# A change to a kernel

A Trainium2 kernel in raw Bass. Each change is traced through the code before it is run; then its result is given, and at the end why.

## The inputs

From the reference program:

~~~python
D_MODEL = 1024
BATCH = 1
SEQ = 256
DEPTH = 1
SC_WIDTH = D_MODEL // 4
SC_GROUPS = 4
SC_KERNEL = 3
SB_HEAD_DIM = 64
SB_HEADS = (D_MODEL // 4) // SB_HEAD_DIM
SB_WIDTH = SB_HEADS * SB_HEAD_DIM
SB_BLOCK = 128
SSM_INNER = D_MODEL // 2
SSM_HEAD_DIM = 64
SSM_HEADS = SSM_INNER // SSM_HEAD_DIM
SSM_GROUPS = 2
SSM_STATE = 64
SSM_CONV = 4
SSM_CHUNK = 256
SSM_CONV_DIM = SSM_INNER + 2 * SSM_GROUPS * SSM_STATE
N_BRANCH = 3
FFN_HIDDEN = -(-8 * D_MODEL // (3 * 256)) * 256
NORM_EPS = 1e-6
N_MOD = 6
PROJ_SIZES = (SC_WIDTH, SC_WIDTH, SC_WIDTH,
              SB_WIDTH, SB_WIDTH, SB_WIDTH,
              SSM_INNER, SSM_CONV_DIM, SSM_HEADS,
              D_MODEL, D_MODEL, D_MODEL)
IN_PROJ = sum(PROJ_SIZES)
MIX_WIDTH = D_MODEL
ATTN_WIDTH = MIX_WIDTH // 2
POOL_WIDTH = MIX_WIDTH - ATTN_WIDTH
N_HEADS = 8
HEAD_DIM = ATTN_WIDTH // N_HEADS
DILATED_BRANCHES = ((128, 1), (512, 4), (2048, 16))
MAX_SPAN = 2048
Q_BLOCK = 128
POOL_WINDOWS = (2, 4, 8, 16)
def setup_inputs(seed=0):
    out = dict(first_inputs(seed))
    for name, value in second_inputs(seed + 1).items():
        if name != "x":
            out[name + "_2"] = value
    return out
def setup_inputs(seed=0):
    import zlib
    import numpy as np
    out = dict(_drawn_inputs(seed))
    spreads = {}
    factors = {'ssm_conv_b': 8.0,
     'ssm_d': 6.394,
     'ssm_norm_w': 4.662,
     'b_ada_2': 5.412,
     'norm1_g_2': 5.341,
     'pool_scale_2': 3.599,
     'norm2_g_2': 3.697}
    for name, (base, spread) in spreads.items():
        noise = np.random.default_rng([zlib.crc32(name.encode()), seed]).standard_normal(out[name].shape)
        drawn = base * np.exp(spread * noise) if base else spread * noise
        out[name] = __import__('jax').numpy.asarray(drawn.astype(out[name].dtype))
    for name, factor in factors.items():
        out[name] = (out[name] * factor).astype(out[name].dtype)
    return out
~~~

## The kernel

This version passes the check below. Parts that the changes do not touch are left out, as marked.

~~~python
from collections import deque
from contextlib import ExitStack
import numpy as np
import concourse.bass as bass
from concourse import mybir
ALU = mybir.AluOpType
ACT = mybir.ActivationFunctionType
F32 = mybir.dt.float32
F32R = mybir.dt.float32r
U32 = mybir.dt.uint32
X = mybir.AxisListType.X
P = 128
D = 1024
# ... lines 14 to 18 left out
FB = 22
PAIRS = FB // 2
# ... lines 21 to 65 left out
for _name, _n in (("c", 8), ("c2", 8), ("mod_b", 96), ("g_pre_mix", 8), ("g_pre_ffn", 8), ("g_post_mix", 8),
                  ("g_post_ffn", 8), ("norm1", 8), ("norm2", 8), ("ssm_b", 6), ("ssm_w", 24), ("sc_w", 6),
                  ("ssm_norm", 4), ("pool_scale", 4), ("ssm_d", 4), ("dt_b", 8), ("a_log", 8),
                  ("ident", P), ("tri", P), ("ones", P), ("suffix", P), ("w_dt", 64),
# ... lines 70 to 75 left out
def build(nc, stream, mod_w, small, x, band, final_g, experts, out):
    with ExitStack() as ctx:
# ... lines 78 to 107 left out
        diag = sb("diag", D)
# ... lines 109 to 116 left out
        ps = ctx.enter_context(nc.psum_tensor("ps", [P, 8, 512], F32))
        BM, BX = 2, 7
# ... lines 119 to 125 left out
        def c_(name, a=0, b=None):
            lo, hi = SMALL[name]
            return sm[:, lo + a:(hi if b is None else lo + b)]
# ... lines 129 to 141 left out
        def early_bank(j):
            return (BM, BX, BM, BM)[j]
# ... lines 144 to 183 left out
        diag2 = mod_sum[:, 4 * T:4 * T + D]
# ... lines 185 to 192 left out
        final_row = diag[:, :]
# ... lines 194 to 216 left out
        gated, x_half, x_sq, x_mean, x_root = sem("gated"), sem("x_half"), sem("x_sq"), sem("x_mean"), sem("x_root")
# ... lines 218 to 220 left out
        diag_ready, row_mm, row_ready = sem("diag_ready"), sem("row_mm"), sem("row_ready")
# ... lines 222 to 234 left out
        silu_done, hid_ready, hid_step = sem("silu_done"), sem("hid_ready"), sem("hid_step")
# ... lines 236 to 324 left out
        @block.tensor
        def _(pe):
            mm = nc.tensor.matmul
            def arrived(kind, j):
                u = AT[kind, j]
                if kind == "wq":
                    pe.wait_ge(query_in[j], 16)
                    return query_w[j]
                if (kind, j) == ("wo2", 2):
                    pe.wait_ge(wo2_in, 16)
                    return spare[:, :]
                pe.wait_ge(w_in[u % RING], 16 * (u // RING + 1))
                return slot[u % RING]
            def mod_sum_over_partitions(m, columns=None):
                for b in range(2):
                    if m < MOD_EARLY and not columns:
                        at = 8 * (m % 2) + 2 * (m // 2) + b
                        o = ps[:, early_bank(m // 2), at:at + 1]
                    else:
                        o = columns[b] if columns else ps[:, BM, 2 * m + b:2 * m + b + 1]
                    at = T * sum_place(m) + b * P
                    last = mm(o, mod_sum[:, at:at + P], c_("ones", 0, 1),
                              start=True, stop=True)
                last.then_inc(mod_used, 1)
            def mod_units(*ms):
                for m in ms:
                    pe.wait_ge(mod_summed, m + 1)
                    if m in MOD_READS:
                        pe.wait_ge(mod_read, MOD_EARLY // 2 + MOD_READS.index(m))
                    elif m in (4, 6):
                        pe.wait_ge(mod_read, (1, 3)[m // 2 - 2])
                    mod_sum_over_partitions(m)
            def gemm_T(w, bank, rhs, new=None):
                for b in range(2):
                    for k in range(KC):
                        if new is not None and b == 0:
                            hT_chunk(new, k)
                        at = (b * KC + k) * P
                        last = mm(ps[:, bank, b * T:(b + 1) * T], w[:, at:at + P], rhs[:, k, :],
                                  start=(k == 0), stop=(k == KC - 1))
                return last
            def parts(kind, j):
                u = AT[kind, j]
                pe.wait_ge(lo_dve, u - SPLIT0 + 1)
                pe.wait_ge(lo_pool, u - SPLIT0 + 1)
                return w_hi[u % RING], w_lo[u % RING]
            def mm3(o, lhs, rhs, start, stop, **kw):
                mm(o, lhs[1], rhs[0], start=start, stop=False, **kw)
                mm(o, lhs[0], rhs[1], start=False, stop=False, **kw)
                return mm(o, lhs[0], rhs[0], start=False, stop=stop, **kw)
            hT_parts = (hT_h, hT_l)
            def gemm3_T(w, bank):
                for b in range(2):
                    for k in range(KC):
                        at = (b * KC + k) * P
                        last = mm3(ps[:, bank, b * T:(b + 1) * T], [v[:, at:at + P] for v in w],
                                   [v[:, k, :] for v in hT_parts], k == 0, k == KC - 1)
                return last
            evacs = [0]
            def bank_free():
                n = evacs[0]
                evacs[0] += 1
                if n >= 2:
                    pe.wait_ge(evac, n - 1)
                return n % 2
            def proj_T(kind, j):
                w = arrived(kind, j)
                gemm_T(w, bank_free(), hT).then_inc(unit_done, 1)
            def transposes(n):
                for t in range(NT):
                    pe.wait_ge(xn_ready, NT * n + t + 1)
                    for k in range(KC):
                        last = nc.tensor.transpose(ps[:, B3 + k // 2, (k % 2) * T + t * P:(k % 2) * T + (t + 1) * P],
                                                   xn[:, t, k * P:(k + 1) * P], c_("ident"))
                        if t == NT - 1 and k % 2:
                            last.then_inc(x_T, 1)
            def hT_chunk(n, k):
                if n == 0:
                    pe.wait_ge(hT_act, k + 1)
                elif k >= 4:
# ... lines 405 to 415 stand in the diff
                    broadcast_half(n, h)
            def wide(kind, j, lhs):
                w = arrived(kind, j)
                bank = B3 + 2 * (j // 2)
                for t in range(NT):
                    for k in range(4):
                        kk = 4 * (j % 2) + k
                        last = mm(ps[:, bank + t, :], lhs[:, kk, t * P:(t + 1) * P], w[:, 512 * k:512 * k + 512],
                                  start=(kk == 0), stop=(kk == KC - 1))
                last.then_inc(unit_done, 1)
            pe.wait_ge(small_in, 16)
            mod_units(0, 1)
            transposes(0)
            def xbc_part(j, *ks):
                w = arrived("xbc", j)
                for b in range(2):
                    for k in ks:
                        pe.wait_ge(hT_act, k + 1)
                        at = (b * KC + k) * P
                        last = mm(ps[:, (0, 1, BX)[j], b * T:(b + 1) * T], w[:, at:at + P], hT[:, k, :],
                                  start=(k == 0 and b == 0), stop=(k == KC - 1), skip_group_check=True)
                if KC - 1 in ks:
                    last.then_inc(unit_done, 1)
            xbc_part(0, 0, 1)
            mod_units(2, 3)
            xbc_part(0, 2, 3)
            mod_units(4, 5)
            xbc_part(1, 0, 1, 2, 3)
            xbc_part(0, 4, 5)
            xbc_part(1, 4, 5)
            mod_units(6, 7)
            pe.wait_ge(mod_read, 2)
            xbc_part(2, 0, 1)
            xbc_part(0, 6, 7)
            xbc_part(1, 6, 7)
            xbc_part(2, 2, 3, 4, 5, 6, 7)
            evacs[0] = 3
            proj_T("sc", 0)
            pe.wait_ge(evac, 3)
            for t in range(NT):
                for k in range(KC):
                    last = mm(ps[:, BX, 8 * t:8 * t + 8], hT[:, k, t * P:(t + 1) * P],
                              c_("w_dt", 8 * k, 8 * k + 8), start=(k == 0), stop=(k == KC - 1))
            last.then_inc(dt_mm, 1)
            for j in range(1, 3):
                proj_T("sc", j)
            for j in range(2):
                proj_T("qk", j)
            w = arrived("v", 0)
            bank = bank_free()
            for t in range(NT):
                for k in range(KC):
                    last = mm(ps[:, bank, t * T:(t + 1) * T], hT[:, k, t * P:(t + 1) * P], w[:, k * T:(k + 1) * T],
                              start=(k == 0), stop=(k == KC - 1))
            last.then_inc(unit_done, 1)
            def sb_scores(h, part, stop):
                r = slice(64 * (h % 2), 64 * (h % 2) + 64)
                q, k = qk[r, h // 2, :], qk[r, 2 + h // 2, :]
                if part == 0:
                    return mm(ps[:, B3 + h, 0:T], k[:, 0:P], q[:, :], start=True, stop=stop)
                return mm(ps[:, B3 + h, T:T + P], k[:, P:T], q[:, P:T], start=True, stop=stop)
            pe.wait_ge(evac, 8)
            for h in range(4):
                sb_scores(h, 0, True)
                last = sb_scores(h, 1, True)
            last.then_inc(sb_z, 1)
            for j in range(2):
                proj_T("z", j)
            for j in range(12):
                proj_T("gl", j)
                if j == 3:
                    mod_units(*range(8, 12))
                if j == 2:
                    pe.wait_ge(sb_lk, 1)
                    for h in range(4):
                        sb_scores(h, 0, False)
                        mm(ps[:, B3 + h, P:T], c_("ones"), sbl[:, h, T:T + P], start=False, stop=False)
                        mm(ps[:, B3 + h, 0:T], c_("suffix"), sbl[:, h, 0:T], start=False, stop=True)
                        sb_scores(h, 1, False)
                        last = mm(ps[:, B3 + h, T:T + P], c_("suffix"), sbl[:, h, T:T + P], start=False, stop=True)
                    last.then_inc(sb_sum, 1)
                if j == 4:
                    for t in range(NT):
# ... lines 499 to 501 left out
                        for b in range(4):
                            last = nc.tensor.transpose(ps[:, BX, b * P:(b + 1) * P], xbc[:, b, t * P:(t + 1) * P],
                                                       c_("ident"))
                        last.then_inc(xs_T, 1)
                if j == 5:
                    pe.wait_ge(a_ready, 1)
                    pe.wait_ge(x_tok_ready, NT)
                    acs = ps[:, BX, 0:16]
                    mm(acs[:, 0:8], c_("tri"), dtb[:, 16:24], start=True, stop=True)
                    mm(acs[:, 8:16], c_("ones"), dtb[:, 16:24], start=True, stop=False)
                    mm(acs[:, 8:16], c_("tri"), dtb[:, 24:32], start=False, stop=True).then_inc(acs_col_mm, 1)
                if j == 6:
# ... lines 514 to 516 left out
                    for h in range(4):
                        r = slice(64 * (h % 2), 64 * (h % 2) + 64)
                        o = ps[r, BX, (h // 2) * T:(h // 2) * T + T]
# ... lines 520 to 549 left out
                if j == 9:
                    pe.wait_ge(ysq_ready, 1)
                    pe.wait_ge(sb_y, 1)
                    for g in range(2):
                        for b in range(2):
                            last = mm(ps[:, BX, g * T:(g + 1) * T], c_("ones"), ysq[:, 2 * g + b, :], start=(b == 0),
                                      stop=(b == 1))
                    last.then_inc(ysum_mm, 1)
            mod_units(*range(16, 20))
            pe.wait_ge(ya_ready, 1)
            pe.wait_ge(yc_ready, 1)
            for j in range(4):
                if j == 1:
                    pe.wait_ge(yms, 1)
                    pe.wait_ge(evac, 23)
                if j >= 2:
                    pe.wait_ge(merged, j - 1)
                w = arrived("br", j)
                banks = (3, 4, 5) if j % 2 == 0 else (6, 7, 0)
                at = 0
                for n, (y, kc) in enumerate(((ya, 2), (yb, 2), (yc, 4))):
                    for b in range(2):
                        for k in range(kc):
                            last = mm(ps[:, banks[n], b * T:(b + 1) * T], w[:, at:at + P], y[:, k, :],
                                      start=(k == 0), stop=(k == kc - 1))
                            at += P
                last.then_inc(unit_done, 1)
            pe.wait_ge(merged, 4)
            for j in range(2):
                wide("wo", j, mT)
                broadcast_half(0, j)
            wo_rest = [arrived("wo", j) for j in (2, 3)]
            for t in range(NT):
                for j in range(2):
                    for k in range(4):
                        kk = 4 * j + k
                        last = mm(ps[:, B3 + 2 + t, :], mT[:, kk, t * P:(t + 1) * P],
                                  wo_rest[j][:, 512 * k:512 * k + 512], start=(kk == 0), stop=(kk == KC - 1))
                    if t == 1:
                        last.then_inc(unit_done, 1)
                if t == 0:
                    last.then_inc(y_tile, 1)
            def tile_transposes(n, t):
                pe.wait_ge(xn_ready, NT * n + t + 1)
                for k in range(KC):
                    last = nc.tensor.transpose(ps[:, B3 + t + 2 * (k // 4), (k % 4) * P:(k % 4 + 1) * P],
                                               xn[:, t, k * P:(k + 1) * P], c_("ident"))
                    if t == 1 and k % 4 == 3:
                        last.then_inc(x_T, 2)
            tile_transposes(1, 0)
            mod_units(*range(20, 24))
            tile_transposes(1, 1)
            def gate_up(j, bank):
                gemm3_T(parts("gu", j), bank).then_inc(unit_done, 1)
            def down(w, first, final):
                for a in range(2):
                    for b in range(2):
                        f, t = (b, a) if final else (a, b)
                        for n in range(2):
                            cols_f = slice(f * D + 512 * n, f * D + 512 * n + 512)
                            last = mm3(ps[:, B3 + 2 * n + t, :],
                                       [v[:, f, t * P:(t + 1) * P] for v in (hid_h, hid_l)],
                                       [v[:, cols_f] for v in w], first and f == 0, final and f == 1,
                                       skip_group_check=True)
                    if final and a == 0:
                        last.then_inc(y_tile, 1)
                last.then_inc(unit_done, 1)
            def first_two(kind, new):
                both = (parts(kind, 0), parts(kind, 1))
                for k in (0, 4, 1, 5, 2, 6, 3, 7):
                    hT_chunk(new, k)
                    for j, w in enumerate(both):
                        for b in range(2):
                            at = (b * KC + k) * P
                            last = mm3(ps[:, j, b * T:(b + 1) * T], [v[:, at:at + P] for v in w],
                                       [v[:, k, :] for v in hT_parts], k == 0 and b == 0, k == KC - 1,
                                       skip_group_check=True)
                        if k == KC - 1:
                            last.then_inc(unit_done, 1)
            first_two("gu", 1)
            pe.wait_ge(hid_ready, 1)
            gate_up(2, 0)
            mod_units(*range(24, MOD_FRONT))
            pe.wait_ge(hid_ready, 2)
# ... lines 634 to 640 stand in the diff
                    pe.wait_ge(lo_dve, 3 * i + (u0 - SPLIT0 + 1 - 6))
                    pe.wait_ge(lo_pool, 3 * i + (u0 - SPLIT0 + 1 - 6))
                    return w_hi[u0 % RING], w_lo[u0 % RING]
                w = parts_of(0)
                pe.wait_ge(hid_ready, 2 * i - 1)
                gemm3_T(w, 0).then_inc(unit_done, 1)
                for n in range(2):
                    pe.wait_ge(mod_summed, 2 * i + (27 + n))
                    mod_sum_over_partitions(n, [ps[:, BM, bass.ds(4 * i + (52 + 2 * n + b), 1)] for b in range(2)])
                w = parts_of(1)
# ... lines 651 to 662 stand in the diff
                pe.wait_ge(evac, 23 + j - 1)
                gemm3_T(w, j % 2).then_inc(unit_done, 1)
            def token_part(kind, j, t, bank):
                w = parts(kind, j)
                for k in range(4):
                    kk = 4 * j + k
                    last = mm3(ps[:, bank, :], [v[:, kk, t * P:(t + 1) * P] for v in hT_parts],
                               [v[:, 512 * k:512 * k + 512] for v in w], kk == 0, kk == KC - 1)
                return last
            def att_scores(b):
                pe.wait_ge(evac, 27)
                if b:
                    pe.wait_ge(at_read, b)
                for n in range(4):
                    h = 4 * b + n
                    r = slice(64 * (h % 2), 64 * (h % 2) + 64)
                    q, k = qk2[r, h // 2, :], qk2[r, 4 + h // 2, :]
                    mm(ps[:, B3 + n, 0:P], q[:, 0:P], k[:, 0:P], start=True, stop=True)
                    last = mm(ps[:, B3 + n, P:384], q[:, P:T], k[:, :], start=True, stop=True)
                last.then_inc(at_s, 1)
            flat = ps[:, :, :].rearrange("p b n -> p (b n)")
            def att_transposes(b):
                pe.wait_ge(at_p, b + 1)
                if b == 0:
                    pe.wait_ge(at_read, 2)
                else:
                    pe.wait_ge(pool_y, 1)
                    pe.wait_ge(evac, 30)
                for n in range(4):
                    for m in range(3):
                        at = 2048 * (1 - b) + 384 * n + P * m
                        last = nc.tensor.transpose(flat[:, at:at + P], pnrm[b][:, n, P * m:P * m + P], c_("ident"))
                last.then_inc(at_T, 1)
            def att_values(b):
                pe.wait_ge(at_pT, b + 1)
                if b:
                    pe.wait_ge(at_o, b)
                else:
                    pe.wait_ge(evac, 31)
                for n in range(4):
                    h = 4 * b + n
                    r = slice(64 * (h % 2), 64 * (h % 2) + 64)
                    o = ps[r, BX, (n // 2) * T:(n // 2) * T + T]
                    mm(o, v2[:, 0, 64 * h:64 * h + 64], pT[:, n, 0:T], start=True, stop=True)
                    last = mm(o[:, P:T], v2[:, 1, 64 * h:64 * h + 64], pT[:, n, T:384], start=False, stop=True,
                              skip_group_check=True)
                last.then_inc(at_pv, 1)
            pe.wait_ge(evac, 26)
            token_part("u2", 0, 0, 0)
            att_scores(0)
            token_part("u2", 0, 1, 1).then_inc(unit_done, 1)
            token_part("u2", 1, 0, 0)
            token_part("u2", 1, 1, 1).then_inc(unit_done, 1)
            broadcast_half(2, 0)
            att_scores(1)
            broadcast_half(2, 1)
            pe.wait_ge(mod_read, MOD_EARLY // 2 + 3)
            token_part("v2", 0, 0, BM)
            pe.wait_ge(band_in, 16)
            pe.wait_ge(evac, 29)
            for g in range(4):
                o = ps[:, g // 2, (g % 2) * T:(g % 2) * T + T]
                mm(o, u2[:, 0, g * P:(g + 1) * P], band_sb[:, 0, g, :], start=True, stop=True)
                last = mm(o[:, P:T], u2[:, 1, g * P:(g + 1) * P], band_sb[:, 1, g, P:T], start=False, stop=True,
                          skip_group_check=True)
            last.then_inc(pool_mm, 1)
            pe.wait_ge(row_ready, 6)
            token_part("v2", 0, 1, BX).then_inc(unit_done, 1)
            att_transposes(0)
            pe.wait_ge(pool_ev, 1)
            for g in range(4):
                last = mm(ps[:, g // 2, (g % 2) * T:(g % 2) * T + T], c_("pool_w", g * P, (g + 1) * P),
                          pooled[:, g, :], start=True, stop=True)
            last.then_inc(pool_out, 1)
            token_part("v2", 1, 0, BM)
            token_part("v2", 1, 1, BX).then_inc(unit_done, 1)
            def wo2_part(j, t, ks=range(4)):
                w = arrived("wo2", j)
                lhs = pool_T if j % 2 else mT
                for k in ks:
# ... lines 743 to 789 left out
            broadcast_half(3, 0)
            wo2_part(2, 1).then_inc(unit_done, 1)
            broadcast_half(3, 1)
            broadcast_half(4, 0)
            broadcast_half(4, 1)
# ... lines 795 to 799 left out
            def sub_scores(h):
                pe.wait_ge(evac, 31 + h + 1)
                if h in (1, 3):
                    pe.wait_ge(row_ready, 10 if h == 1 else 12)
                if h >= 2:
                    pe.wait_ge(s_ready, h - 1)
                for t in range(NT):
                    for p in range(2):
                        last = mm(ps[:, (BM, BX)[h % 2], (2 * t + p) * P:(2 * t + p + 1) * P],
# ... lines 809 to 815 left out
                gemm_T(w, h % 2, hT).then_inc(unit_done, 1)
            def expert_sums(n0, n1):
                for n in range(n0, n1):
                    t = n // TOPK % NT
                    pe.wait_ge(spread_ready, n + 1)
                    first, final = n in (0, TOPK), n >= EXPERTS_EACH - 2 * TOPK and n % TOPK == TOPK - 1
                    for b in range(2):
                        last = mm(ps[:, B3 + 2 * t + b, :], spread_w[n // FEW % 2][:, n % FEW, :],
                                  row[ROW_OF[n]][:, D + 512 * b:D + 512 * b + 512], start=first, stop=final)
                        if n == EXPERTS_EACH - 1:
                            last.then_inc(y_done, 1)
                    if n < EXPERTS_EACH - 1:
                        last.then_inc(row_used, 1)
            done = 0
            for h in range(1, HEADS):
                n = ROWS_BEFORE_QUERY[h]
                expert_sums(done, n)
                head_query(h)
                done = n + 4
                if h == 3:
                    pe.wait_ge(s_ready, 2)
                    broadcast_half(5, 0)
                    expert_sums(n, n + 3)
                    broadcast_half(5, 1)
                    expert_sums(n + 3, n + 6)
                    done = n + 6
                else:
                    expert_sums(n, done)
                sub_scores(h)
            expert_sums(done, EXPERTS_EACH)
        @block.scalar
        def _(act):
            step = Steps(act, act_step)
            A = nc.scalar.activation
            def squares(n, source, outs):
                for m, (s, o) in enumerate(zip(source, outs)):
                    A(o, s, ACT.Square, accum_out=stat[:, 8 * (n % 4) + m:8 * (n % 4) + m + 1]).then_inc(sq_sum, 1)
            def y_square(n, t, b):
                at = 16 * n - 8 + 2 * t + b
                A(spare[:, 1024 * t + 512 * b:1024 * t + 512 * b + 512], ps[:, B3 + 2 * b + t, :], ACT.Square,
                  accum_out=stat[:, at:at + 1]).then_inc(y_sq, 1)
            def y_square_root(n, t):
                act.wait_ge(y_mean, NT * (n - 1) + t + 1)
                A(stat[:, 30 + 4 * n + t:31 + 4 * n + t], stat[:, 46 + 4 * n + t:47 + 4 * n + t], ACT.Sqrt)\
                    .then_inc(y_root, 1)
            def x_squares(n, t):
                for b in range(2):
                    act.wait_ge(x_half, 4 * (n - 1) + 2 * t + b + 1)
                    at = 16 * n - 4 + 2 * t + b
                    A(cut(areaA, 6144 + 1024 * t + 512 * b, 512), x_sb[:, t, 512 * b:512 * b + 512], ACT.Square,
                      accum_out=stat[:, at:at + 1]).then_inc(x_sq, 1)
            def x_square_root(n, t):
                act.wait_ge(x_mean, NT * (n - 1) + t + 1)
                A(stat[:, 32 + 4 * n + t:33 + 4 * n + t], stat[:, 48 + 4 * n + t:49 + 4 * n + t], ACT.Sqrt)\
                    .then_inc(x_root, 1)
            def square_root(n, w):
                act.wait_ge(mean_sq, n + 1)
                A(stat[:, 32 + 2 * (n % 8):32 + 2 * (n % 8) + w], stat[:, 48 + 2 * (n % 8):48 + 2 * (n % 8) + w],
                  ACT.Sqrt).then_inc(root, 1)
            def hT_part(n):
                for k in range(KC if n == 0 else 4):
                    act.wait_ge(x_T, KC // 2 * n + (k // 2 + 1 if n == 0 else 2 * (k // 4) + 2))
                    src = transposed(n, k)
                    act.wait_ge(col_ready, 2 * (k // 2) + 2 if n == 0 else (8, 10, 11, 15)[n])
                    scale, bias = (cols[:, c + k:c + k + 1] for c in (16 * n, 16 * n + 8))
                    A(by_tile(hT[:, k, :]), src, ACT.Identity, scale=scale, bias=bias).then_inc(hT_act, 1)
                    if n in (1, 2):
                        A(by_tile(hT_h[:, k, :]), src, ACT.Identity, scale=scale, bias=bias).then_inc(hTh_act, 1)
            def hT_tile(t):
                act.wait_ge(col_ready, 15)
                for k in range(KC):
                    act.wait_ge(x_T, KC // 2 * (3 + t) + 2 * (k // 4) + 2)
                    A(hT[:, k, t * P:(t + 1) * P], ps[:, B3 + t + 2 * (k // 4), (k % 4) * P:(k % 4 + 1) * P],
                      ACT.Identity, scale=cols[:, 48 + k:49 + k], bias=cols[:, 56 + k:57 + k]).then_inc(hT_act, 1)
            def copy_out(kind, j, dst, func=ACT.Identity, scale=1.0, bank=0, w=512):
                act.wait_ge(unit_done, DONE(kind, j))
                src = ps[:, bank, :].rearrange("p (b t) -> p b t", b=2)
                A(dst, src, func, scale=scale).then_inc(evac, 1)
            def split_hi(u, i=0):
                act.wait_ge(w_in[u % RING], i * 16 + 16 * (u // RING + 1))
# ... lines 896 to 904 stand in the diff
            gate_halves = [gate_row[:, 0:512], gate_row[:, 512:1024]]
            act.wait_ge(c_in, 16)
            A(cols[:, 48:64], c_("c", 0, 16), ACT.Silu).then_inc(c_silu, 1)
            act.wait_ge(x_in, 16)
            squares(0, [x_sb[:, t, :] for t in range(NT)], [xn[:, t, :] for t in range(NT)])
            square_root(0, 2)
            act.wait_ge(small_in, 16)
            A(dtb[:, 32:40], c_("a_log"), ACT.Exp).then_inc(a_exp, 1)
            hT_part(0)
            n = 0
            for j in range(3):
                copy_out("xbc", j, xbc_raw[:, 2 * j:2 * j + 2, 3:], bank=(0, 1, BX)[j])
                n += 1
            for j in range(3):
                copy_out("sc", j, sc[:, 2 * j:2 * j + 2, :], bank=n % 2)
                n += 1
            act.wait_ge(dt_lin, 2)
            A(dtb[:, 64:80], dtb[:, 48:64], ACT.Exp, scale=-1.0).then_inc(dt_exp, 1)
            act.wait_ge(dt_one, 1)
            A(dtb[:, 96:112], dtb[:, 80:96], ACT.Ln).then_inc(dt_log, 1)
            for j in range(2):
                copy_out("qk", j, qk[:, 2 * j:2 * j + 2, :], scale=(0.125 if j == 0 else 1.0), bank=n % 2)
                n += 1
            copy_out("v", 0, v1, bank=n % 2)
            n += 1
            z4 = ps[:, B3:B3 + 4, 0:384]
            act.wait_ge(sb_z, 1)
            step(A(sbl, z4, ACT.Abs))
            step.wait()
            step(A(sbl, sbl, ACT.Exp, scale=-1.0))
            step.wait()
            A(sbl, sbl, ACT.Ln, bias=1.0).then_inc(sb_log, 1)
            for b in range(6):
                act.wait_ge(conv_done, b + 1)
                A(xbc[:, b, :], xbc[:, b, :], ACT.Silu, bias=c_("ssm_b", b, b + 1)).then_inc(xbc_ready, 1)
            for j in range(2):
                copy_out("z", j, zg[:, 2 * j:2 * j + 2, :], func=ACT.Silu, bank=n % 2)
                n += 1
            for j in range(12):
                copy_out("gl", j, gates[:, 2 * j:2 * j + 2, :], func=ACT.Sigmoid, bank=n % 2)
                n += 1
                if j == 4:
                    act.wait_ge(sb_arg, 1)
                    A(sba, sba, ACT.Exp).then_inc(sb_att, 1)
                    for t in range(NT):
                        act.wait_ge(xs_T, t + 1)
                        A(x_tok[:, t, :], ps[:, BX, :], ACT.Identity).then_inc(x_tok_ready, 1)
                if j == 6:
                    act.wait_ge(sb_out, 1)
                    A(yb, ps[:, BX, :].rearrange("p (b t) -> p b t", b=2), ACT.Identity).then_inc(sb_y, 1)
                if j == 6:
                    for hh in range(2):
                        act.wait_ge(dec_arg, 8 * hh + 8)
                        A(decay[:, 4 * hh:4 * hh + 4, :], decay[:, 4 * hh:4 * hh + 4, :], ACT.Exp)\
                            .then_inc(dec_exp, 1)
                if j == 9:
                    act.wait_ge(yms, 1)
                    A(ysq[:, 0:2, :], ysq[:, 0:2, :], ACT.Sqrt).then_inc(yroot, 1)
            row_copy(0, gate_halves)
            act.wait_ge(merged, 4)
            split_hi(SPLIT0)
            A(stat[:, 46:47], c_("ones", 0, 1), ACT.Sqrt)
            act.wait_ge(unit_done, DONE("wo", 1))
            y_square(1, 0, 0)
            y_square(1, 1, 0)
            act.wait_ge(y_tile, 1)
            y_square(1, 0, 1)
            y_square_root(1, 0)
            x_squares(1, 0)
            x_square_root(1, 0)
            act.wait_ge(unit_done, DONE("wo", 3))
            y_square(1, 1, 1)
            y_square_root(1, 1)
            x_squares(1, 1)
            x_square_root(1, 1)
            split_hi(SPLIT0 + 1)
            hT_part(1)
            split_hi(SPLIT0 + 2)
            for f in range(2):
# ... lines 984 to 991 stand in the diff
                    act.wait_ge(hid_ready, 2 * i + (f - 1))
                    A(sg[:, f, :], ps[:, f, 0:T], ACT.Silu).then_inc(silu_done, 1)
                    if f == 0:
                        split_hi(SPLIT0 + 5 - 3, i)
# ... lines 996 to 1002 stand in the diff
                y_square(2, 0, b)
            y_square_root(2, 0)
            act.wait_ge(unit_done, DONE("dn", PAIRS - 1))
            for b in range(2):
                y_square(2, 1, b)
            y_square_root(2, 1)
            x_squares(2, 0)
            x_squares(2, 1)
            x_square_root(2, 0)
            x_square_root(2, 1)
            split_hi(AT["qk2", 2])
            hT_part(2)
            for j in range(4):
                copy_out("qk2", j, qk2[:, 2 * j:2 * j + 2, :], bank=j % 2)
                split_hi(AT["qk2", 3] + j)
            split_hi(AT["v2", 1])
            def token_major(kind, dst, banks):
                act.wait_ge(unit_done, DONE(kind, 1))
                for t in range(NT):
                    A(dst[:, t, :], ps[:, banks[t], :], ACT.Identity).then_inc(evac, 1)
            def att_exp(b):
                act.wait_ge(at_max, b + 1)
                for n in range(4):
                    for t, (lo, hi) in enumerate(((0, P), (P, 384))):
                        A(pnrm[b][:, n, lo:hi], pexp[:, n, lo:hi], ACT.Exp, scale=0.125,
                          bias=stat[:, 4 * t + n:4 * t + n + 1]).then_inc(at_exp, 1)
            def pT_copy(b):
                act.wait_ge(at_T, b + 1)
                if b:
                    act.wait_ge(at_pv, b)
                at = 2048 * (1 - b)
                A(pT, flat_ps[:, at:at + 1536].rearrange("p (a b) -> p a b", a=4), ACT.Identity).then_inc(at_pT, 1)
            def o_copy(b):
                act.wait_ge(at_pv, b + 1)
                A(mT[:, 2 * b:2 * b + 2, :], ps[:, BX, :].rearrange("p (b t) -> p b t", b=2), ACT.Identity)\
                    .then_inc(at_o, 1)
            flat_ps = ps[:, :, :].rearrange("p b n -> p (b n)")
            att_exp(0)
            token_major("u2", u2, (0, 1))
            act.wait_ge(gated, 8)
            row_copy(2, gate_halves)
            att_exp(1)
            act.wait_ge(pool_mm, 1)
            A(pooled, flat_ps[:, 0:1024].rearrange("p (a b) -> p a b", a=4), ACT.Identity).then_inc(pool_ev, 1)
            pT_copy(0)
            act.wait_ge(pool_out, 1)
            for g in range(4):
                A(pool_T[:, g, :], flat_ps[:, g * T:(g + 1) * T], ACT.Identity,
                  scale=c_("pool_scale", g, g + 1)).then_inc(act_step if g < 3 else pool_y, 1)
            step.n += 3
            token_major("v2", v2, (BM, BX))
            o_copy(0)
            pT_copy(1)
            o_copy(1)
            A(stat[:, 46:47], c_("ones", 0, 1), ACT.Sqrt)
            def residual_root(t):
                act.wait_ge(res_done, 1 + t)
                A(xn[:, t, :], x_sb[:, t, :], ACT.Square, accum_out=stat[:, 8 + t:9 + t]).then_inc(sq_sum, 1)
                act.wait_ge(mean_sq, 2 + t)
                A(stat[:, 42 + t:43 + t], stat[:, 58 + t:59 + t], ACT.Sqrt).then_inc(root, 1)
            residual_root(0)
            hT_tile(0)
            act.wait_ge(q_first_mm, 1)
            A(cut(qh[:, 0, :], 0, 2, T)[:, :, 0:P], cut(ps[:, 0, :], 0, 2, T)[:, :, 0:P], ACT.Identity)\
                .then_inc(q_first, 1)
            act.wait_ge(s_first_mm, 1)
            A(score[0][:, 0:T], ps[:, BM, 0:T], ACT.Identity).then_inc(s_first, 1)
            row_copy(3, scale_row)
            row_copy(4, shift_row)
            def score_copy(h):
                act.wait_ge(s_mm, h + 1)
                if h >= 4:
                    act.wait_ge(idx_ready, 2 * h - 5)
                A(score[h], ps[:, (BM, BX)[h % 2], :], ACT.Identity).then_inc(s_ready, 1)
            def head_copy(h):
                act.wait_ge(unit_done, DONE("wq", h))
                if h >= 2:
                    act.wait_ge(s_mm, h - 1)
                A(qh[:, h % 2, :], ps[:, h % 2, :], ACT.Identity).then_inc(evac, 1)
            def gate_exp(n):
# ... lines 1083 to 1085 left out
            def weigh(n):
# ... lines 1087 to 1093 left out
                step(A(weight, weight, ACT.Identity, scale=gate_h[h % 2][:, t, n % TOPK:n % TOPK + 1]))
# ... lines 1095 to 1097 left out
                A(spread_w[n // FEW % 2][:, n % FEW, :], c_("ident"), ACT.Identity, scale=weight)\
# ... lines 1099 to 1104 left out
            A(cut(qh[:, 0, :], 0, 2, T)[:, :, P:T], cut(ps[:, 0, :], 0, 2, T)[:, :, P:T], ACT.Identity).then_inc(evac, 1)
            act.wait_ge(s_mm, 1)
            A(score[0][:, T:2 * T], ps[:, BM, T:2 * T], ACT.Identity).then_inc(s_ready, 1)
            for n in range(EXPERTS_EACH):
                if n:
                    weigh(n)
                for h in range(1, HEADS):
                    first = ROWS_BEFORE_QUERY[h]
                    if n == first + 2:
                        head_copy(h)
                        if h == 3:
                            half_copy(5, 0, gate_halves[0])
                    if h == 3 and n == first + 5:
                        half_copy(5, 1, gate_halves[1])
# ... lines 1119 to 1129 left out
            A(stat[:, 46:47], c_("ones", 0, 1), ACT.Sqrt)
# ... lines 1131 to 1137 left out
            A(xn[:, 1, 512:], y_tmp[:, 0:512], ACT.Identity, scale=stat[:, 45:46]).then_inc(last_out, 1)
# ... lines 1139 to 1211 left out
        def _(dve):
# ... lines 1213 to 1234 left out
            def gate_y(n, t, b):
                half = slice(512 * b, 512 * b + 512)
                dve.wait_ge(y_sq, 4 * (n - 1) + (2 * t + b if n == 2 else 2 * b + t) + 1)
                V.tensor_tensor(xn[:, t, half], ps[:, B3 + 2 * b + t, :], gate_row[:, half], ALU.mult).then_inc(gated, 1)
            def add_y(n, t):
# ... lines 1240 to 1243 left out
                dve.wait_ge(gated, 4 * (n - 1) + (2 + 2 * t if n == 2 else 3 + t))
                for b in range(2):
                    half = slice(512 * b, 512 * b + 512)
                    V.scalar_tensor_tensor(out=x_sb[:, t, half], in0=xn[:, t, half], scalar=r, in1=x_sb[:, t, half],
# ... lines 1248 to 1336 left out
            diag3 = diag[:, :].rearrange("p (k n) -> p k n", k=8)
            def spread(n, vec):
# ... lines 1339 to 1342 left out
                V.tensor_tensor(diag2.rearrange("p (k n) -> p k n", k=8) if n == 4 else diag3, ident8,
# ... lines 1344 to 1373 left out
            step(V.tensor_tensor(lin.rearrange("p (t h) -> p t h", t=NT),
                                 ps[:, BX, 0:16].rearrange("p (t h) -> p t h", t=NT),
# ... lines 1376 to 1433 left out
            V.tensor_copy(dtb[:, 176:192], ps[:, BX, 0:16]).then_inc(acs_read, 1)
# ... lines 1435 to 1463 left out
            V.tensor_scalar(ysq[:, 0:2, :], ps[:, BX, :].rearrange("p (b t) -> p b t", b=2), 1.0 / (2 * P), EPS, ALU.mult,
# ... lines 1465 to 1498 left out
            dve.wait_ge(row_ready, 2)
# ... lines 1500 to 1504 left out
            def hidden(f, i=0):
# ... lines 1506 to 1510 left out
                V.tensor_tensor(hid_l[:, f, :], hid[:, f, :], hid_h[:, f, :].bitcast(F32), ALU.subtract)\
                    .then_inc(hid_ready, 1)
# ... lines 1513 to 1547 left out
            dve.wait_ge(row_ready, 4)
# ... lines 1549 to 1603 left out
            def last_attention_residual(t):
                if t == 0:
                    dve.wait_ge(row_ready, 6)
# ... lines 1607 to 1752 left out
            def with_rows(t, n, rows, op):
                dve.wait_ge(row_ready, 2 * n + 2)
                dve.wait_ge(x_T, KC // 2 * (4 + t))
                for b in range(2):
                    half = xn[:, t, 512 * b:512 * b + 512]
                    step(V.tensor_tensor(half, half, rows[b], op))
# ... lines 1759 to 1763 left out
            def last_residual(t, b):
                half = slice(512 * b, 512 * b + 512)
                step(V.tensor_tensor(y_tmp[:, half], ps[:, B3 + 2 * t + b, :], gate_row[:, half], ALU.mult))
                step.wait()
                ins = V.tensor_tensor(x_sb[:, t, half], x_sb[:, t, half], y_tmp[:, half], ALU.add)
# ... lines 1769 to 1791 left out
            for n in range(8, EXPERTS_EACH):
# ... lines 1793 to 1798 left out
                if n == EXPERTS_EACH - 12:
                    dve.wait_ge(row_ready, 12)
# ... lines 1801 to 1852 left out
def _constants():
# ... lines 1854 to 1867 left out
    return {
        "ident": p == c, "tri": p <= c, "ones": np.ones((P, P)), "suffix": p >= c,
# ... lines 1870 to 1873 left out
def kernel(**inputs):
# ... lines 1875 to 1886 left out
    hidden = FB * P
    gu = f["w_ffn_in"].reshape(KC, P, 2, FB, P).transpose(3, 1, 2, 0, 4).reshape(FB, P, UNIT)
# ... lines 1889 to 1936 left out
~~~

## The check

Each version is built for the chip and then run in the instruction-level simulator with its race detector on. The run must end, and the outputs must be finite and agree with the reference within bounds. A version can fail by a data race, a semaphore race, a deadlock, NaN or inf, wrong values, a read of memory that it has not written, or a refusal by the build. The simulator fills memory that was never written with NaN and refuses most reads of bytes that still belong to an earlier tile.

## Change 1, to the kernel above

~~~diff
--- before.py
+++ after.py
@@ -405,11 +405,11 @@
                     pe.wait_ge(hT_dve, 4 * (n - 1) + k - 3)
                 else:
                     pe.wait_ge(hT_lo, 4 * (n - 1) + k + 1)
-            def broadcast_half(n, h):
+            def broadcast_half(n, h, bank=BX):
                 pe.wait_ge(diag_ready, n + 1)
-                if 2 * n + h > 0:
+                if bank == BX and 2 * n + h > 0:
                     pe.wait_ge(row_ready, 2 * n + h)
-                mm(ps[:, BX, :], c_("ones"), (diag2 if n == 4 else diag)[:, 512 * h:512 * h + 512], start=True, stop=True)\
+                mm(ps[:, bank, :], c_("ones"), (diag2 if n == 4 else diag)[:, 512 * h:512 * h + 512], start=True, stop=True)\
                     .then_inc(row_mm, 1)
             def broadcast_row(n):
                 for h in range(2):
@@ -634,7 +634,6 @@
             down(parts("dn", 0), True, False)
             mod_units(MOD_FRONT, MOD_FRONT + 1)
             gate_up(3, 1)
-            broadcast_half(1, 0)
             with pe.Fori(2, PAIRS) as i:
                 def parts_of(n):
                     u0 = AT["gu", 4] + n
@@ -651,12 +650,15 @@
                 pe.wait_ge(hid_ready, 2 * i)
                 down(w, False, False)
                 gemm3_T(parts_of(2), 1).then_inc(unit_done, 1)
-            broadcast_half(1, 1)
+            broadcast_half(1, 0)
+            pe.wait_ge(hid_ready, FB - 1)
+            broadcast_half(1, 1, 0)
             pe.wait_ge(hid_ready, FB)
             down(parts("dn", PAIRS - 1), False, True)
             tile_transposes(2, 0)
             tile_transposes(2, 1)
             evacs[0] = 24
+            pe.wait_ge(row_ready, 4)
             first_two("qk2", 2)
             for j in range(2, 4):
                 w = parts("qk2", j)
@@ -896,9 +898,9 @@
                 if u >= SPLIT0 + RING:
                     act.wait_ge(unit_done, i * RING + (u - RING + 1))
                 A(w_hi[u % RING], slot[u % RING], ACT.Identity).then_inc(hi_ready, 1)
-            def half_copy(n, h, half):
+            def half_copy(n, h, half, bank=BX):
                 act.wait_ge(row_mm, 2 * n + h + 1)
-                A(half, ps[:, BX, :], ACT.Identity).then_inc(row_ready, 1)
+                A(half, ps[:, bank, :], ACT.Identity).then_inc(row_ready, 1)
             def row_copy(n, halves):
                 for h in range(2):
                     half_copy(n, h, halves[h])
@@ -984,8 +986,6 @@
                 act.wait_ge(unit_done, DONE("gu", f))
                 A(sg[:, f, :], ps[:, f, 0:T], ACT.Silu).then_inc(silu_done, 1)
                 split_hi(SPLIT0 + 3 + f)
-            act.wait_ge(gated, 4)
-            half_copy(1, 0, gate_halves[0])
             with act.Fori(1, PAIRS) as i:
                 for f in range(2):
                     act.wait_ge(unit_done, 3 * i + (AT["gu", 2 + f] - 3 + 1))
@@ -996,7 +996,9 @@
                         split_hi(SPLIT0 + 6 - 3, i)
                     else:
                         split_hi(SPLIT0 + 7 - 3, i)
-            half_copy(1, 1, gate_halves[1])
+            act.wait_ge(gated, 4)
+            half_copy(1, 0, gate_halves[0])
+            half_copy(1, 1, gate_halves[1], 0)
             A(stat[:, 46:47], c_("ones", 0, 1), ACT.Sqrt)
             act.wait_ge(y_tile, 2)
             for b in range(2):
~~~

### Trace

1. The diff, hunk by hunk.
 - `broadcast_half` gains `bank=BX`. It waits on `row_ready` only when the bank is BX (7), and writes `ps[:, bank, :]` with `row_mm` +1.
 - PE: `broadcast_half(1, 0)` leaves its place before `pe.Fori(2, PAIRS)`.
 - PE: after the loop come `broadcast_half(1, 0)` on bank 7, a wait for `hid_ready` 21, `broadcast_half(1, 1, 0)` on bank 0, and before `first_two("qk2", 2)` a wait for `row_ready` 4.
 - `half_copy` gains a bank for its read.
 - ACT: the `gated` 4 wait and `half_copy(1, 0, ...)` leave their place before the loop.
 - ACT: after the loop they stand before `half_copy(1, 1, gate_halves[1], 0)`, which reads bank 0.

2. Do the other callers change? `broadcast_half(0, j)`, (2, ·), (3, ·), (4, ·) and (5, ·) pass no bank, so `bank == BX` holds and the wait is 2n+h as before. `row_copy` calls `half_copy` without a bank, so it reads bank 7. Only n=1, h=1 differs, and both sides name bank 0 there. This closes.

3. Do the row semaphores count the same? PE issues (0,0), (0,1), (1,0), (1,1), giving `row_mm` 1 to 4. ACT waits 2n+h+1, which is 3 for (1,0) and 4 for (1,1), and raises `row_ready` to 3 and 4. Each semaphore has one incrementing engine in the printed lines. `broadcast_half(2, 0)` later waits for `row_ready` 4, and `dve.wait_ge(row_ready, 4)` still means both halves of row 1. The counts agree.

4. Is bank 7 free for (1,0) after the loop? The wait is `row_ready` >= 2, raised when ACT has copied row 0's second half out of bank 7. Between that and here the printed PE lines write banks 3 to 6 (`wo_rest`, `down`, transposes), 0 and 1 (gate/up), and BM=2 (mod sums). BX is untouched. `diag_ready` 2 guards the source, and the source was already kept until (1,1) after the loop in the earlier version. This closes.

5. Is bank 0 free for (1,1)? The loop runs i=2 to 10, with PAIRS=11.
 - At i=2 PE waits `hid_ready` 3, then `gemm3_T(w, 0)` puts gu unit 4 in bank 0, and `gemm3_T(parts_of(2), 1)` puts unit 5 in bank 1.
 - At i=6 the wait is 11 before unit 12 in bank 0.
 - At i=10 the wait is 19 before unit 20 in bank 0, and unit 21 goes to bank 1.
 The new wait is FB-1 = 21. Increment number f+1 belongs to unit f, so 21 says unit 20 is through `hidden`.

6. Does that increment really come after both readers of bank 0? ACT reads `ps[:, f, 0:T]` for Silu and increments `silu_done`. The DVE body has left-out lines, but the printed increment is on `hid_l = hid - hid_h`, which needs `hid`, the product from the silu and the up half. The loop's own reuse rule, `hid_ready` 2i-1 before overwriting unit 2i-2, is the same relation: 3 frees unit 2, 19 frees unit 18, 21 frees unit 20. PE's own earlier matmuls into bank 0 precede it, since the Trainium skill's TensorE page states that matmuls start and complete in program order. No reader of bank 0 remains.

7. Could a bank conflict arise with the neighbours? While PE writes bank 0, ACT may still Silu unit 21 in bank 1, or copy bank 7, and DVE may read bank 1. Those are other banks. While ACT copies bank 0, PE runs `down` into banks 3 to 6. The next PE write to bank 0 is in `first_two("qk2", 2)`, and the new `pe.wait_ge(row_ready, 4)` stands directly before it. Value 4 is raised by the copy from bank 0 itself. Ordered.

8. Does the broadcast spoil an accumulation in bank 0? The broadcast uses `start=True` over 512 columns, and unit 20's group ended before it. `first_two` then starts with k=0, b=0 on bank 0, which by the Trainium skill's PSUM page clears the bits of the whole bank on the written quadrants, so b=1 at k=0 overwrites. No stale row value is added.

9. Is there a cycle? PE's wait for 21 needs ACT's Silu at i=10, f=0, and the DVE hidden step. ACT does these inside its loop, before the moved `gated` wait and copies. ACT's splits inside the loop need weights and unit counts that are unaffected by the rows. After the loop ACT needs `gated` 4, raised by the n=1 gating long before, then `row_mm` 3 and 4. PE's (1,0) needs `diag_ready` 2 and `row_ready` 2, both from earlier; (1,1) needs 21. ACT then proceeds to `y_tile` 2, raised by PE's last `down`, which waits for `hid_ready` 22 and not for the row. PE's `row_ready` 4 wait follows the transposes, whose `xn_ready` depends on DVE's `add_y`, the gating after `row_ready` 4, and ACT's squares, all of them after the two copies on ACT. No arrow returns.

10. Does a printed consumer need the first half during the loop? The printed DVE waits are `row_ready` 2, 4, 6 and 12, with none at 3. `row_mm` 4 came after the loop in the old version too, so a rewrite of `diag` gated on it keeps its place. DVE's and Pool's remaining row waits are left out, and nothing printed points to a wait for 3.

11. What did the removed waits order besides the row? ACT's `gated` 4 before the loop protected `gate_row` from overwriting while DVE reads it for n=1. It still precedes the copies. The loop's writes to `sg` do not rest on it, since `sg` was written for f=0 and f=1 before it already. PE's dropped waits guarded only `diag` and BX. For n=2, `gate_y` reads `gate_row` after `row_ready` 4, when both halves hold row 1.

12. Are the operands legal? Bank 0 takes one 512-column fp32 output, a full 2 KiB, with the same shapes as bank 7, and ACT may read PSUM. This closes.

13. The riskiest new access is the row broadcast into bank 0 while pair 10 is finishing. `pe.wait_ge(hid_ready, FB - 1)` closes it on the front side, and `pe.wait_ge(row_ready, 4)` before `first_two` closes it behind. No fault survives the tests, and the forecast is a pass, with small doubt left for the unseen DVE lines.

Verdict before the run: it passes the check (chance of passing: 93 in 100).

### Result

The version passed the check. It also gave the right result on a Trainium2 chip.

## Why change 1 passed

A near version failed with a data race:

~~~text
PsumBankConflict: PSUM bank conflict (core 0): PE WRITE(ps) and the earlier Activation READ(ps) both use PSUM bank 0, partitions 0-31, and nothing orders them: the earlier instruction is Activation instruction #130 and engine PE is only synchronized with Activation instructions through #129.
Prior Instruction I-3164 : ACT Activation wait:S[hid_ready]>=R[Activation_tmp_3161] out=[dt.float32@areaA_set:[[8216, 128], [1, 256]]] in=[dt.float32@ps_set:[[4096, 128], [1, 256]], 0, 1, 0] func=ActivationFunctionType.Silu  update:S[silu_done]++1
[cut]
~~~

From that version to this one:

~~~diff
--- before.py
+++ after.py
@@ -652,4 +652,5 @@
                 gemm3_T(parts_of(2), 1).then_inc(unit_done, 1)
             broadcast_half(1, 0)
+            pe.wait_ge(hid_ready, FB - 1)
             broadcast_half(1, 1, 0)
             pe.wait_ge(hid_ready, FB)
~~~

The place most likely to break is the row's second half going into PSUM bank 0, which holds gate/up unit 20 in the loop's last trip (i = 10). ACT still reads that bank with `A(sg[:, f, :], ps[:, f, 0:T], ACT.Silu)` at f = 0.

`pe.wait_ge(hid_ready, FB - 1)` holds the broadcast until `hid_ready` is 21. The printed increment for unit 20 sits on `hid_l = hid - hid_h`, downstream of that Silu, so 21 means the Silu has read bank 0.

The near version lacks only this wait. PE's last wait on that count was then `pe.wait_ge(hid_ready, 2 * i)`, 20 at i = 10, which covers units 0 to 19. The message names PE's write and a Silu read of `ps`, 256 columns, bank 0, with PE synchronized one ACT instruction short. That Silu is very likely the f = 0 one of i = 10.

Behind the broadcast, `pe.wait_ge(row_ready, 4)` stands before `first_two("qk2", 2)`, so ACT's copy of bank 0 is done before the bank is rewritten.

The rule that two engines must not touch one bank and quadrant at once is in the Trainium skill's PSUM page and in the message.

The trace in hindsight. The forecast was right. Steps 5 and 6 decided it: bank 0 holds unit 20, and 21 frees it; the near run confirms that 20 is not enough.

Step 4 holds in "BX is untouched" for the span it names, from the copy of row 0's second half to this place. The earlier `banks = (3, 4, 5) if j % 2 == 0 else (6, 7, 0)` do write bank 7, but before `broadcast_half(0, j)`.

Step 10 is false in its list of the printed DVE waits: `with_rows` also waits with `dve.wait_ge(row_ready, 2 * n + 2)`. That value is even for every n, so there is still no printed DVE wait at 3 and the step's conclusion stands. Step 6 leaned on left-out `hidden` lines, and step 10 on unseen row waits; the pass settles both for the simulator, and the chip run gave the right result.

To carry over. When a matmul is moved into a PSUM bank that another engine still reads, check that a wait in front covers that bank's last reader, counting the semaphore through the loop's final trip, and that a wait behind covers the new reader before the bank is reused.
